# A change to a kernel

A Trainium2 kernel in raw Bass. Each change is traced through the code before it is run; then its result is given, and at the end why.

## The inputs

From the reference program:

~~~python
D_MODEL = 1024
BATCH = 1
SEQ = 256
DEPTH = 4
N_MIXERS = 3
N_LAYERS_A = (DEPTH + 2) // 3
N_LAYERS_B = (DEPTH + 1) // 3
N_LAYERS_C = DEPTH // 3
HEAD_DIM = 64
ROT_DIM = HEAD_DIM // 4
ROPE_THETA = 500000.0
NORM_EPS = 1e-6
NEG_INF = -1e30
Q_BLOCK = 128
DIFF_HEADS = D_MODEL // (2 * HEAD_DIM)
DIFF_QK_WIDTH = DIFF_HEADS * 2 * HEAD_DIM
DIFF_V_DIM = 2 * HEAD_DIM
DIFF_SUBLN_EPS = 1e-5
MOBA_HEADS = D_MODEL // HEAD_DIM
MOBA_BLOCK = 256
MOBA_TOPK = 3
NSA_HEADS = D_MODEL // HEAD_DIM
NSA_GROUPS = NSA_HEADS // 4
NSA_REP = NSA_HEADS // NSA_GROUPS
NSA_Q_BLOCK = 64
CMP_LEN = 32
CMP_STRIDE = 16
CMP_HIDDEN = 4 * HEAD_DIM
SLC_BLOCK = 64
SLC_TOPK = 16
WINDOW = 512
FORCED_SCORE = 1e9
NSA_KV_WIDTH = NSA_GROUPS * HEAD_DIM
NSA_IN_WIDTH = NSA_HEADS * HEAD_DIM + 6 * NSA_KV_WIDTH + 3 * NSA_HEADS
D_FF = 2816
DEPTH_2 = 2
RET_HEADS = D_MODEL // 128
RET_QK_DIM = 64
RET_V_DIM = 128
RET_QK = RET_HEADS * RET_QK_DIM
RET_V = RET_HEADS * RET_V_DIM
CHUNK = 128
N_MOD = 6
def setup_inputs(seed=0):
    out = dict(first_inputs(seed))
    for name, value in second_inputs(seed + 1).items():
        if name != "x":
            out[name + "_2"] = value
    return out
def setup_inputs(seed=0):
    import zlib
    import numpy as np
    out = dict(_drawn_inputs(seed))
    spreads = {}
    factors = {'b_ada_2': 8.0, 'norm1_2': 8.0, 'pool_scale_2': 8.0, 'norm2_2': 8.0, 'final_norm_2': 2.869}
    for name, (base, spread) in spreads.items():
        noise = np.random.default_rng([zlib.crc32(name.encode()), seed]).standard_normal(out[name].shape)
        drawn = base * np.exp(spread * noise) if base else spread * noise
        out[name] = jnp.asarray(drawn.astype(out[name].dtype))
    for name, factor in factors.items():
        out[name] = (out[name] * factor).astype(out[name].dtype)
    return out
~~~

## The kernel

This version passes the check below. Parts that the changes do not touch are left out, as marked.

~~~python
import math
from contextlib import ExitStack
import numpy as np
import concourse.bass as bass
from concourse import mybir
F32 = mybir.dt.float32
F32R = mybir.dt.float32r
BF16 = mybir.dt.bfloat16
ALU = mybir.AluOpType
ACT = mybir.ActivationFunctionType
AX = mybir.AxisListType
P = 128
D = 1024
S = 256
KC = D // P
# ... lines 16 to 26 left out
SCALE = 0.125
# ... lines 28 to 78 left out
NSA_BLOCKS = ((1024, 512), (1536, 512), (2048, 512), (0, 512), (2560, 48), (512, 512))
# ... lines 80 to 89 left out
        self.buf, self.turn, self.src, self.rows, self.free, self.after = i % 4, i // 4 + 1, src, rows, free, after
def build(nc, a, out, mods):
    ctx = ExitStack()
    with ctx:
# ... lines 94 to 102 left out
        def sb(name, shape, dt=F32):
            return take("sb", name, shape, dt)
        def stage_sb(name, shape, dt=F32):
# ... lines 106 to 112 left out
        XH = sb("XH", [P, KC, S], F32R)
        XL = sb("XL", [P, KC, S], F32R)
# ... lines 115 to 118 left out
        G = [sb(f"G{i}", [P, D]) for i in range(4)]
        M = sb("M", [P, 2, D])
        JUNK = sb("JUNK", [P, D], BF16)
        CST = sb("CST", [P, NSMALL])
        ST = sb("ST", [P, 128])
# ... lines 124 to 130 left out
        ps = ctx.enter_context(nc.psum_tensor("ps", [P, 8, 512], F32))
# ... lines 132 to 145 left out
        for st in steps:
# ... lines 147 to 150 left out
        def tile_ffn_in(w, jp, half, st):
            src = w[half * 512:(half + 1) * 512, :].rearrange("(c p) n -> p c n", p=P)
            loads = []
            for ch in ((0, 2), (2, 4)) if not plan else ((0, 4),):
                for gu in range(2):
                    def dst(r, gu=gu, ch=ch):
                        return r[:, :].rearrange("p (c g n) -> p c g n", c=4, g=2)[:, ch[0]:ch[1], gu, :]
# ... lines 158 to 165 stand in the diff
                    between(r0 // 256)
        def tile_cols(w, c0, nw, half, st, kind="w", what=None):
            plan.append(Tile(kind, [(lambda r: r[:, 0:4 * nw].rearrange("p (c n) -> p c n", c=4),
                                     w[half * 512:(half + 1) * 512, c0:c0 + nw].rearrange("(c p) n -> p c n", p=P))],
                             2 * nw, what, st))
        def tiles_proj(w, st):
            for c0, nw in blocks_of(WIDTH[st.kind]):
                tile_cols(w, c0, nw, 0, st)
                tile_cols(w, c0, nw, 1, st)
        def tiles_ffn(w_in, w_out, st):
# ... lines 176 to 184 left out
            tile_rows(w_out, st, lambda r: ada_at({0: (1, 0), 2: (1, 1), 4: (2, 0), 6: (2, 1)}, r))
        for st in steps:
            if st.kind == "ffn":
                tiles_ffn(a["ffn_w_in"][st.i, st.j], a["ffn_w_out"][st.i, st.j], st)
            elif st.kind == "ffn2":
                tiles_ffn(a["w_ffn_in_2"][st.i], a["w_ffn_out_2"][st.i], st)
# ... lines 191 to 197 stand in the diff
                    tile_cols(a["nsa_w_in"][st.j], c0, nw, 1, st)
                tile_rows(a["nsa_w_out"][st.j], st)
            else:
                tiles_proj(a[f"{st.kind}_w_in"][st.j], st)
                tile_rows(a[f"{st.kind}_w_out"][st.j], st)
# ... lines 203 to 213 left out
        def gains_at(n):
# ... lines 215 to 217 left out
            k2 = (n - st.w0) % 4
            return [GC[:, st.k % 2, 2 * k2 + c:2 * k2 + c + 1] for c in range(2)]
        for st in steps:
# ... lines 221 to 224 left out
        s_g = [sem(f"s_g{i}") for i in range(4)]
# ... lines 226 to 232 left out
        s_mixw = sem("s_mixw")
# ... lines 234 to 238 left out
        s_used = sem("s_used")
# ... lines 240 to 255 left out
        s_cp = sem("s_cp")
# ... lines 257 to 264 left out
        s_tn = sem("s_tn")
# ... lines 266 to 269 left out
        s_sc = sem("s_sc")
        s_ma = sem("s_ma")
# ... lines 272 to 280 left out
        s_mix = sem("s_mix")
        s_eq = sem("s_eq")
        s_ev = sem("s_ev")
        s_er = sem("s_er")
        s_ef = sem("s_ef")
        s_o = sem("s_o")
        s_of = sem("s_of")
        s_oh = sem("s_oh")
        s_ol = sem("s_ol")
# ... lines 290 to 315 left out
        s_pb = sem("s_pb")
        s_pl = sem("s_pl")
        s_pg = sem("s_pg")
        s_ph = sem("s_ph")
        s_pll = sem("s_pll")
        s_pe0 = sem("s_pe0")
        s_pd = sem("s_pd")
# ... lines 323 to 392 left out
        for st in steps:
# ... lines 394 to 400 left out
        for st in steps:
# ... lines 402 to 413 left out
                x["QT"] = stage_sb(f"QT{k}", [P, 8, S])
                x["KT"] = stage_sb(f"KT{k}", [P, 8, S])
                x["SB"] = stage_sb(f"SB{k}", [P, 3, 2, 384])
# ... lines 417 to 430 left out
                x["QT"] = stage_sb(f"QT{k}", [P, 8, S])
# ... lines 432 to 452 left out
                x["SB"] = stage_sb(f"SB{k}", [P, 3, 2, 384])
            else:
                x["VV"] = stage_sb(f"VV{k}", [P, 2, D])
                x["GW"] = stage_sb(f"GW{k}", [P, 2, D])
                x["GA"] = stage_sb(f"GA{k}", [P, 2, 2 * D])
                x["PI"] = stage_sb(f"PI{k}", [P, 2, 512])
                x["QT"] = stage_sb(f"QT{k}", [P, 4, S])
                x["KT"] = stage_sb(f"KT{k}", [P, 4, S])
                x["DEC"] = stage_sb(f"DEC{k}", [P, 8, 384])
                x["WG"] = stage_sb(f"WG{k}", [P, 4, P])
                x["PSC"] = stage_sb(f"PSC{k}", [P, 4])
# ... lines 464 to 466 left out
                x["SB"] = stage_sb(f"SB{k}", [P, 3, 2, 384])
                x["PL"] = stage_sb(f"PL{k}", [P, 4, S])
        pair = {"diff": 8, "moba": 8, "nsa": 16, "mix2": 4}
        soft = {"diff": 8, "moba": 8, "nsa": 16}
        signals = {
# ... lines 472 to 475 left out
            "rp": {"diff": 4, "moba": 4, "nsa": 5, "mix2": 2}, "rt": {"diff": 4, "moba": 4, "nsa": 5, "mix2": 2},
            "tb": {"diff": 4, "moba": 4, "nsa": 6, "mix2": 2}, "tn": {"diff": 8, "moba": 8, "nsa": 12, "mix2": 4},
            "mk": {"diff": 1, "moba": 1, "nsa": 1}, "lam": {"diff": 4}, "lex": {"diff": 1}, "sgn": {"diff": 1},
            "mixw": {"diff": 32, "mix2": 48},
            "sc": pair, "ma": {"mix2": 4}, "nm": soft, "ex": soft, "rc": soft,
            "cf": {"diff": 8}, "df": {"diff": 8, "nsa": 16}, "p1": {"nsa": 16}, "d0": {"nsa": 16}, "pf": soft, "pt": soft, "mix": pair,
            "eq": {"diff": 16, "mix2": 16}, "ev": {"diff": 8, "mix2": 4}, "er": {"diff": 8, "mix2": 4},
# ... lines 483 to 489 stand in the diff
        for st in steps:
            st.c = {name: before(st.k, per) for name, per in signals.items()}
        def bank_of(i):
# ... lines 493 to 507 left out
        def _(e):
            def rows_of_x(t):
                e.dma_start(H[:, t, :], a["x"][0, t * P:(t + 1) * P, :]).then_inc(s_h0[t], 16)
            def windows_of(st, h):
                if h == 0:
                    e.wait_ge(s_used, steps[st.k - 1].w1)
# ... lines 514 to 518 left out
                for t in range(2):
                    r0 = h * 1024 + t * 512
                    e.dma_start(st.t["TM"][:, t, 0:1024].rearrange("p (c n) -> p c n", c=4),
                                w[st.j, 1, r0:r0 + 512, :].rearrange("(c p) n -> p c n", p=P)).then_inc(s_cw, 16)
            rows_of_x(0)
            for t in plan:
# ... lines 525 to 530 left out
                for n, (dst, src) in enumerate(t.loads):
                    first = t.i == 0 and n < 2
                    e.dma_start(dst(RAW[t.buf]), src).then_inc(s_first if first else s_raw[t.buf], 16)
# ... lines 534 to 542 left out
        def _(e):
# ... lines 544 to 546 left out
            def turn(dst, srcs):
# ... lines 548 to 550 left out
            def flip(t, h, b, signal, rows=M):
                turn(ps[:, b, :], [rows[:, t, (4 * h + c) * P:(4 * h + c + 1) * P] for c in range(4)]).then_inc(signal, 1)
# ... lines 553 to 601 left out
            def later_block(st, n, nw, between=None, b=None):
                if b is None:
                    b = 2 * ((n + 1) % 2)
                if n >= 2:
                    e.wait_ge(s_cp, st.c["cp"] + n - 1)
                for k2 in range(4):
                    if between is not None:
                        between(k2)
                    w = st.w0 + 4 * n + k2
                    taken(w)
                    for t in range(2):
                        i = tokens_by(w, k2, t, b, nw, None, None)
                    i.then_inc(s_used, 1)
            def rows_by(w, th, tl, chunks, groups, ready, hook, end0):
                k0 = 0
                for size in groups:
                    for t in range(2):
                        for k in range(k0, k0 + size):
                            if t == 0:
                                taken(w + k)
                            s = (w + k) % NSPLIT
                            ready(k, t)
                            for x, qs in ((th, (HI, LO)), (tl, (HI,))):
                                for q in qs:
                                    for nh in range(2):
                                        i = e.matmul(ps[:, 4 + 2 * t + nh, :], x(k, t), q[s][:, nh * 512:nh * 512 + 512],
                                                     start=(k == 0 and q is HI and x is th),
                                                     stop=(k == chunks - 1 and x is tl))
                            if t == 1:
                                i.then_inc(s_used, 1)
                            elif k == chunks - 1:
                                i.then_inc(end0, 1)
                            hook(k, t)
                    k0 += size
            def no_hook(k, t):
# ... lines 637 to 681 left out
            def scores(st, i, q, k, decay=False, b=None):
                b = 2 * (i % 2) if b is None else b
                for j in range(2):
                    if decay:
                        ops = ((0, 256, k(j, 0, 128), q(j, 0, 256)), (256, 128, k(j, 128, 128), q(j, 128, 128)))
                    else:
                        ops = ((0, 128, q(j, 0, 128), k(j, 0, 128)), (128, 256, q(j, 128, 128), k(j, 0, 256)))
                    masked = not decay
                    for m, (c0, nw, x, y) in enumerate(ops):
                        o = e.matmul(ps[:, b + j, c0:c0 + nw], x, y, start=not (masked and m), stop=not masked,
                                     skip_group_check=masked)
                if masked:
                    IB, MB = st.t["IB"], st.t["MB"]
                    if i == 0:
                        e.wait_ge(s_mk, st.c["mk"] + 1)
                    for j in range(2):
                        for c0 in (0, 256):
                            o = e.matmul(ps[:, b + j, c0:c0 + P], IB[:, :], MB[:, :], start=False, stop=True,
                                         skip_group_check=True)
                o.then_inc(s_sc, 1)
# ... lines 702 to 704 left out
            def probs_turned(st, i, nj):
                SB = st.t["SB"]
# ... lines 707 to 711 left out
            def outputs(st, i, src, u, b, nj, dv, v):
                for j in range(nj):
                    for t in range(2):
                        for kt in range(t + 1):
                            c0 = (0, 128, 256)[t + kt]
                            o = e.matmul(ps[:, b, (t * nj + j) * dv:(t * nj + j + 1) * dv], src[:, u, j, c0:c0 + P],
                                         v(j, kt), start=(kt == 0), stop=(kt == t))
                o.then_inc(s_mix, 1)
            def outputs_by_columns(st, u, b, first, v):
                PT = st.t["PT"]
# ... lines 722 to 727 left out
            def rows_of_outputs(st, w, hook, end0):
                def ready(k, t):
                    if k % 4 == 0:
                        e.wait_ge(s_ol, st.c["ol"] + 2 * (k // 4) + t + 1)
                rows_by(w, lambda k, t: XH[:, k, t * P:(t + 1) * P], lambda k, t: XL[:, k, t * P:(t + 1) * P],
                        8, [4, 4], ready, hook, end0)
            def outputs_flipped(st, half, o):
                e.wait_ge(s_o, st.c["o"] + o)
                for t in range(2):
                    if half == 1:
                        e.wait_ge(s_ol, st.c["ol"] + t + 1)
                    flip(t, half, 2 * t + half, s_of)
            def turns_of_qk(st, n):
                TM = st.t["TM"]
                e.wait_ge(s_rt, st.c["rt"] + n + 1)
                turned_block(st, n, [TM[:, t, n * 512 + c * P:n * 512 + (c + 1) * P] for t in range(2) for c in range(4)])
            def pair_scores(st, i):
                QT, KT = st.t["QT"], st.t["KT"]
                scores(st, i, lambda j, c0, n: QT[64 * j:64 * j + 64, i, c0:c0 + n],
                       lambda j, c0, n: KT[64 * j:64 * j + 64, i, c0:c0 + n], False, bank_of(i))
# ... lines 748 to 755 left out
                def mixed(i):
                    e.wait_ge(s_pt, c["pt"] + i + 1)
                    if i >= 2:
                        e.wait_ge(s_o, c["o"] + (2 * (i - 1) if diff else i - 1))
                    outputs(st, i, st.t["PT"], i % 2, 6 + i % 2, nj, P if diff else 64, value(i))
# ... lines 761 to 795 left out
            def nsa(st):
                c, x = st.c, st.t
                TM, QT, KSW, DT, E, HS, HK, HV, KC, VB, PC, PTC = (x[v] for v in (
# ... lines 799 to 818 left out
                def value(u):
                    c0 = (1792, 2304)[u % 2] + (u // 4) * 64
# ... lines 821 to 870 left out
                def compressed_scores(half):
                    for p in range(4 * half, 4 * half + 4):
                        r0 = 32 * (p % 4)
# ... lines 874 to 909 left out
                def turned(u):
                    SB = x["SB"]
# ... lines 912 to 921 left out
                def mixed(u):
                    p = u // 2
                    e.wait_ge(s_pt, c["pt"] + u + 1)
                    e.wait_ge(s_p1, c["p1"] + u + 1)
                    if u == 0:
                        e.wait_ge(s_tn, c["tn"] + 12)
                    elif u == 2:
                        e.wait_ge(s_cc, 1)
                    elif u % 2 == 0 and p >= 2:
                        e.wait_ge(s_ol, c["ol"] + p - 1)
                    outputs_by_columns(st, u, 6 + p % 2, u % 2 == 0, value(u))
# ... lines 933 to 947 left out
                for u in range(17):
# ... lines 949 to 952 left out
                    if u < 14:
                        if u == 1:
                            e.wait_ge(s_cp, c["cp"] + 5)
# ... lines 956 to 976 left out
                def ready(k, t):
                    if (k, t) == (0, 0):
                        e.wait_ge(s_pt, c["pt"] + 15)
                        e.wait_ge(s_p1, c["p1"] + 15)
                        e.wait_ge(s_ol, c["ol"] + 4)
                    elif (k, t) == (0, 1):
                        e.wait_ge(s_ol, c["ol"] + 8)
                def hook(k, t):
                    if (k, t) == (0, 0):
                        mixed(15)
                        compressed(7)
                    last_hook(st, k, t, 8)
                rows_by(st.w0 + 24, lambda k, t: XH[:, k, t * P:(t + 1) * P], lambda k, t: XL[:, k, t * P:(t + 1) * P],
                        8, [4, 4], ready, hook, s_end0)
# ... lines 991 to 1048 stand in the diff
                    if k % 4 == 0:
                        e.wait_ge(s_wl, c["wl"] + 2 * t + k // 4 + 1)
                def second(k, t):
                    if (k, t) == (1, 0):
# ... lines 1053 to 1076 left out
        def _(e):
# ... lines 1078 to 1080 left out
            def split(upto):
                for n in range(made[0], min(upto, NS)):
                    t, h = split_of[n]
                    if t.i == 0:
                        e.wait_ge(s_raw[t.buf] if h else s_first, 32)
                    elif h == 0:
                        e.wait_ge(s_raw[t.buf], t.landed)
                    if n >= NSPLIT:
                        e.wait_ge(s_used, n - NSPLIT + 1)
                    g = gains_at(n)
                    if g is None:
                        e.activation(HI[n % NSPLIT][:, 0:t.width], RAW[t.buf][:, h * t.width:(h + 1) * t.width],
                                     ACT.Copy).then_inc(s_hi, 1)
# ... lines 1094 to 1102 left out
            def square(src, total, scale, signal):
                u = squares[0] % 2
                squares[0] += 1
                if squared[u] is not None:
                    e.wait_ge(*squared[u])
                signalled[signal.name] += 1
                squared[u] = (signal, signalled[signal.name])
                e.activation(JUNK[:, u * 512:u * 512 + src.shape[1]], src, ACT.Square, scale=scale,
                             accum_out=total).then_inc(signal, 1)
            def high(t, h, b, turned, n, signal):
                e.wait_ge(turned, n)
                e.activation(XH[:, 4 * h:4 * h + 4, t * P:(t + 1) * P], ps[:, b, :].rearrange("p (c n) -> p c n", n=P),
                             ACT.Copy).then_inc(signal, 1)
# ... lines 1116 to 1209 left out
            def turned_out(st, q, X, scale=1.0, b=4):
                e.wait_ge(s_tb, st.c["tb"] + q + 1)
                for t in range(2):
                    e.activation(X[:, :, t * P:(t + 1) * P], ps[:, b + t, :].rearrange("p (c n) -> p c n", n=P), ACT.Copy,
                                 scale=scale).then_inc(s_tn, 1)
# ... lines 1215 to 1217 left out
            def exps(st, i, b=None):
                c, X, NM, SM = st.c, st.t["SB"][:, i % 3], st.t["NM"], st.t["SM"]
# ... lines 1220 to 1234 left out
            def outputs_high(st, half):
                for t in range(2):
                    high(t, half, 2 * t + half, s_of, st.c["of"] + 2 * half + t + 1, s_oh)
# ... lines 1238 to 1241 left out
            def diff_or_moba(st):
                c, TM, QT, KT = st.c, st.t["TM"], st.t["QT"], st.t["KT"]
# ... lines 1244 to 1247 left out
                for n in range(6):
                    if n == 5:
                        split(st.w0 + 27)
                        exps(st, 0, bank_of(0))
                        if diff:
                            LS = st.t["LS"]
# ... lines 1254 to 1259 left out
                    if 1 <= n <= 4:
                        X, scale = (QT, SCALE) if n < 3 else (KT, 1.0)
                        turned_out(st, n - 1, X[:, 4 * ((n - 1) % 2):4 * ((n - 1) % 2) + 4, :], scale)
                def sums(i):
                    e.wait_ge(s_mix, c["mix"] + i + 1)
                    e.wait_ge(s_rc, c["rc"] + i + 1)
                    for t in range(2):
                        square(ps[:, 6 + i % 2, t * P:(t + 1) * P], ST[:, 32 + 6 * i + t:33 + 6 * i + t],
                               st.t["RC"][:, i, t, 0:1], s_eq)
# ... lines 1269 to 1279 left out
            def nsa(st):
                c, x = st.c, st.t
                TM, QT, KSW, XC, GS, HS, HK, HV, KC, PC, PTC, PT = (x[v] for v in (
# ... lines 1283 to 1286 left out
                def block_out(n):
                    c0, nw = NSA_BLOCKS[n]
# ... lines 1289 to 1337 left out
                def scores_copied(half):
                    e.wait_ge(s_cq, half + 1)
                    e.activation(x["CT"][:, half * S:half * S + S], ps[:, 6 + half, 0:S], ACT.Copy).then_inc(s_cr, 1)
# ... lines 1341 to 1353 left out
                def first_head(u):
                    e.wait_ge(s_pf, c["pf"] + u + 1)
                    if u >= 2:
                        e.wait_ge(s_mix, c["mix"] + u - 1)
                    e.activation(PT[:, u % 2, 0, :], ps[:, 2 if u == 15 else 4, 0:384], ACT.Copy).then_inc(s_pt, 1)
                def pair_high(p):
                    e.wait_ge(s_co, c["co"] + p + 1)
                    e.activation(XH[:, p, :], ps[:, 6 + p % 2, 0:S], ACT.Copy).then_inc(s_oh, 1)
# ... lines 1362 to 1382 left out
                split(st.w1 + 2)
            def mix2(st):
                c, x = st.c, st.t
# ... lines 1386 to 1392 stand in the diff
                        dst, func = TQ[:, n], ACT.Copy
                    elif n < 4:
                        dst, func = VV[:, :, (n - 2) * 512:(n - 1) * 512], ACT.Copy
                    elif n < 6:
                        dst, func = GW[:, :, (n - 4) * 512:(n - 3) * 512], ACT.Silu
                    elif n == 6:
                        dst, func = PI[:, :, :], ACT.Copy
                    else:
                        dst, func = GA[:, :, (n - 7) * 512:(n - 6) * 512], ACT.Sigmoid
# ... lines 1402 to 1421 stand in the diff
                split(st.w0 + 62)
                for h in range(2):
                    high(1, h, 2 + h, s_wf, c["wf"] + h + 3, s_wh)
# ... lines 1425 to 1430 left out
        def _(e):
            at = [0, 0]
            def split(upto):
                while at[0] < len(plan):
                    t = plan[at[0]]
                    if t.kind == "w":
# ... lines 1437 to 1441 left out
                        if g is None:
                            e.tensor_tensor(LO[n % NSPLIT][:, 0:w], RAW[t.buf][:, at[1] * w:(at[1] + 1) * w],
                                            HI[n % NSPLIT][:, 0:w].bitcast(F32), ALU.subtract).then_inc(s_lo, 1)
# ... lines 1445 to 1460 left out
            def ada_tile(t):
                q, half = t.what
                A = t.step.t["ACC"][:, q, :]
                if q == 0 and half == 0 and t.step.k > 0:
                    e.wait_ge(s_used, steps[t.step.k - 1].w1)
# ... lines 1466 to 1477 left out
            def low(t, h, b, made, n, signal):
                e.wait_ge(made, n)
                e.tensor_tensor(XL[:, 4 * h:4 * h + 4, t * P:(t + 1) * P], ps[:, b, :].rearrange("p (c n) -> p c n", n=P),
                                XH[:, 4 * h:4 * h + 4, t * P:(t + 1) * P].bitcast(F32), ALU.subtract).then_inc(signal, 1)
# ... lines 1482 to 1512 left out
            def modulated(b):
# ... lines 1514 to 1520 left out
                for t in range(2):
                    n0, n1, v2, r2 = stats_of(k, t)[4:8]
                    def beside(h):
# ... lines 1524 to 1637 left out
            def outputs_low(st, half):
                for t in range(2):
                    low(t, half, 2 * t + half, s_oh, st.c["oh"] + 2 * half + t + 1, s_ol)
# ... lines 1641 to 1649 left out
            def diff(st):
                c, x = st.c, st.t
                TM, SB, SM, RC, CF, LM, LS, SGN = (x[v] for v in ("TM", "SB", "SM", "RC", "CF", "LM", "LS", "SGN"))
# ... lines 1653 to 1669 left out
                def difference(i):
# ... lines 1671 to 1677 left out
                    X = SB[:, i % 3]
# ... lines 1679 to 1682 left out
                def in_place(i):
                    r = ST[:, 36 + 6 * i:38 + 6 * i]
                    e.wait_ge(s_er, c["er"] + i + 1)
                    e.tensor_tensor(r, r, RC[:, i, :, 0], ALU.mult).then_inc(s_ef, 1)
                    e.wait_ge(s_ef, c["ef"] + i + 1)
                    for t in range(2):
                        e.scalar_tensor_tensor(out=M[:, t, i * P:(i + 1) * P], in0=ps[:, 6 + i % 2, t * P:(t + 1) * P],
                                               scalar=r[:, t:t + 1], in1=SGN[:, :], op0=ALU.mult, op1=ALU.mult
                                               ).then_inc(s_o, 1)
# ... lines 1692 to 1707 left out
            def moba(st):
# ... lines 1709 to 1712 left out
                def in_place(i):
                    e.wait_ge(s_rc, c["rc"] + i + 1)
                    e.wait_ge(s_mix, c["mix"] + i + 1)
                    e.tensor_tensor(M[:, :, i * P:(i + 1) * P].rearrange("p t (h d) -> p t h d", d=64),
                                    ps[:, 6 + i % 2, 0:256].rearrange("p (t h d) -> p t h d", t=2, d=64),
                                    RC[:, i].unsqueeze(3).to_broadcast([P, 2, 2, 64]), ALU.mult).then_inc(s_o, 1)
# ... lines 1719 to 1732 left out
            def nsa(st):
                c, x = st.c, st.t
                TM, XC, E, KC, HV, VB, PC, MC, SC, CC, CG, PT, RC, GS, SB = (x[v] for v in (
# ... lines 1736 to 1740 left out
                def rotated(n):
                    c0, w = ((1024, 256), (1536, 256), (2048, 256), (0, 512), (512, 512))[n]
# ... lines 1743 to 1803 left out
                def less_maxima(h):
# ... lines 1805 to 1808 left out
                    e.tensor_tensor(pc, pc, mc.unsqueeze(3).to_broadcast([P, 2, 8, 15]), ALU.subtract).then_inc(s_cm, 1)
                def compressed_weights(h):
                    pc, sc, cc = PC[:, :, 8 * h:8 * h + 8, 0:15], SC[:, :, 8 * h:8 * h + 8], CC[:, :, 8 * h:8 * h + 8]
                    e.wait_ge(s_ce, h + 1)
                    e.tensor_reduce(sc, pc, AX.X, ALU.add).then_inc(s_cm, 1)
                    e.wait_ge(s_cm, 6 * h + 4)
                    e.reciprocal(cc, sc).then_inc(s_cm, 1)
                    e.wait_ge(s_cm, 6 * h + 5)
                    e.tensor_tensor(cc, cc, GS[:, :, 8 * h:8 * h + 8, 0], ALU.mult).then_inc(s_cg2, 1)
                    e.wait_ge(s_cg2, h + 1)
                    e.tensor_tensor(pc, pc, cc.unsqueeze(3).to_broadcast([P, 2, 8, 15]), ALU.mult).then_inc(s_cm, 1)
# ... lines 1820 to 1849 left out
                pair_low(7)
                split(st.w1 + 2)
            def mix2(st):
# ... lines 1853 to 1870 stand in the diff
                        e.wait_ge(s_pe0, c["pe0"] + 1)
                    else:
# ... lines 1873 to 1900 stand in the diff
                        e.wait_ge(s_pe0, c["pe0"] + 2)
                    else:
                        e.wait_ge(s_used, st.w0 + 56)
                    for h in range(2):
                        m = part(M[:, t, :], h)
                        e.tensor_tensor(m, GA[:, t, h * 512:(h + 1) * 512], ps[:, 4 + 2 * t + h, :], ALU.mult
# ... lines 1907 to 1914 stand in the diff
                    low(0, h, h, s_wh, c["wh"] + h + 1, s_wl)
                gated(1)
                split(st.w0 + 62)
                for h in range(2):
                    low(1, h, 2 + h, s_wh, c["wh"] + h + 3, s_wl)
# ... lines 1920 to 1926 left out
        def _(e):
            e.memset(NH[:, :], -0.5).then_inc(s_const, 1)
            e.memset(ONE[:, :], 1.0).then_inc(s_const, 1)
            def load(g):
# ... lines 1931 to 1934 left out
                e.dma_start(G[g.buf][:, :], g.src).then_inc(s_g[g.buf], 16)
            def columns(b):
                if b.k >= 2:
                    e.wait_ge(s_used, steps[b.k - 1].w0)
# ... lines 1939 to 1981 left out
            def ffn(st):
                ROW = st.t["ROW"]
                load_for(bounds[st.k + 1])
                if st.ada:
# ... lines 1986 to 1989 left out
                    for q, (l, blk) in enumerate(st.ada):
                        e.wait_ge(s_row, st.c["row"] + q + 1)
                        e.dma_start(mods[l:l + 1, blk * 512:(blk + 1) * 512], ROW[32 * q:32 * q + 1, :]).then_inc(s_mods, 16)
            def outputs_roots(st, width, eps, at, pairs):
                for i in range(pairs):
                    ss, v, r = (ST[:, at + 3 * width * i + j * width:at + 3 * width * i + (j + 1) * width] for j in range(3))
                    e.wait_ge(s_eq, st.c["eq"] + width * (i + 1))
                    e.tensor_scalar(v, ss, 1.0 / P, eps, ALU.mult, ALU.add).then_inc(s_ev, 1)
                    e.wait_ge(s_ev, st.c["ev"] + i + 1)
                    e.tensor_tensor(r, v, NH[:, 0:width], ALU.pow).then_inc(s_er, 1)
            def diff(st):
                load_for(bounds[st.k + 1])
                phase(st)
                e.dma_start(st.t["SGN"][:, :], a["diff_subln"][st.j, :].partition_broadcast(P)).then_inc(s_mixw, 16)
                e.dma_start(st.t["LM"][:, :, :].rearrange("p a b -> p (a b)"),
                            a["diff_lambda"][st.j].rearrange("a b -> (a b)").partition_broadcast(P)).then_inc(s_mixw, 16)
# ... lines 2006 to 2008 left out
            def nsa(st):
                TM, DT = st.t["TM"], st.t["DT"]
# ... lines 2011 to 2019 left out
                SB, CG = st.t["SB"], st.t["CG"]
# ... lines 2021 to 2026 left out
            def mix2(st):
                x = st.t
                for g in st.bands:
                    load(g)
                phase(st)
                e.dma_start(x["DEC"][:, :, :].rearrange("p h n -> p (h n)"), a["decay"]).then_inc(s_mixw, 16)
# ... lines 2033 to 2040 stand in the diff
            e.dma_start(CS[:, :], a["c_2"][0, :].rearrange("(k p) -> p k", p=P), allow_slow_non_contiguous=True
                        ).then_inc(s_c, 16)
            for u in range(2):
                e.dma_start(W2D[:, :, u, :], a["nsa_cmp_w2"][0, 0].rearrange("(c p) d -> p c d", p=P)).then_inc(s_nw, 16)
# ... lines 2045 to 2078 left out
~~~

## The check

Each version is built for the chip and then run in the instruction-level simulator with its race detector on. The run must end, and the outputs must be finite and agree with the reference within bounds. A version can fail by a data race, a semaphore race, a deadlock, NaN or inf, wrong values, a read of memory that it has not written, or a refusal by the build. The simulator fills memory that was never written with NaN and refuses most reads of bytes that still belong to an earlier tile.

## Change 1, to the kernel above

~~~diff
--- before.py
+++ after.py
@@ -158,8 +158,8 @@
                     c0 = gu * FF + jp * 256
                     loads.append((dst, src[:, ch[0]:ch[1], c0:c0 + 256]))
             plan.append(Tile("w", loads, HW, None, st))
-        def tile_rows(w, st, between=None):
-            for r0 in range(0, w.shape[0], 256):
+        def tile_rows(w, st, between=None, first=0):
+            for r0 in [(first + r) % w.shape[0] for r in range(0, w.shape[0], 256)]:
                 plan.append(Tile("w", [(lambda r: r[:, :].rearrange("p (c n) -> p c n", c=2),
                                         w[r0:r0 + 256, :].rearrange("(c p) n -> p c n", p=P))], HW, None, st))
                 if between is not None:
@@ -191,7 +191,7 @@
             elif st.kind == "mix2":
                 tiles_proj(a["w_in_2"][st.i], st)
                 for name in ("w_pool_o_2", "w_ret_o_2", "w_out_2"):
-                    tile_rows(a[name][st.i], st)
+                    tile_rows(a[name][st.i], st, None, 512 if name == "w_ret_o_2" else 0)
             elif st.kind == "nsa":
                 for c0, nw in NSA_BLOCKS:
                     tile_cols(a["nsa_w_in"][st.j], c0, nw, 0, st)
@@ -483,7 +483,7 @@
             "ef": {"diff": 8}, "o": {"diff": 16, "moba": 8, "mix2": 16}, "cg": {"nsa": 16}, "co": {"nsa": 8},
             "of": {"diff": 4, "moba": 4, "mix2": 4}, "oh": {"diff": 4, "moba": 4, "nsa": 8, "mix2": 4},
             "ol": {"diff": 4, "moba": 4, "nsa": 8, "mix2": 4},
-            "pb": {"mix2": 4}, "pl": {"mix2": 4}, "pg": {"mix2": 4}, "ph": {"mix2": 4}, "pll": {"mix2": 4},
+            "pb": {"mix2": 4}, "pl": {"mix2": 2}, "pg": {"mix2": 4}, "ph": {"mix2": 4}, "pll": {"mix2": 4},
             "pe0": {"mix2": 2}, "pd": {"mix2": 2}, "gt": {"mix2": 4}, "gm": {"mix2": 4},
             "wf": {"mix2": 4}, "wh": {"mix2": 4}, "wl": {"mix2": 4},
         }
@@ -991,58 +991,96 @@
             def mix2(st):
                 c, x = st.c, st.t
                 TQ, QT, KT, VV, PI, PL, WG = (x[v] for v in ("TQ", "QT", "KT", "VV", "PI", "PL", "WG"))
+                def pair_scores(i):
+                    scores(st, i, lambda j, c0, n: QT[64 * j:64 * j + 64, i, c0:c0 + n],
+                           lambda j, c0, n: KT[64 * j:64 * j + 64, i, c0:c0 + n], True, 6 if i else 4)
+                def pair_outputs(i):
+                    e.wait_ge(s_ma, c["ma"] + i + 1)
+                    outputs(st, i, x["SB"], i % 3, 4 + i % 2, 2, P, lambda j, kt: VV[:, kt, (2 * i + j) * P:(2 * i + j + 1) * P])
+                def bands():
+                    e.wait_ge(s_cp, c["cp"] + 7)
+                    e.wait_ge(s_ma, c["ma"] + 4)
+                    for g in range(4):
+                        band = st.bands[g // 2]
+                        if g % 2 == 0:
+                            e.wait_ge(s_g[band.buf], 16 * band.turn)
+                        bd = G[band.buf][:, (g % 2) * 512:(g % 2) * 512 + 512]
+                        c0 = (g % 2) * S
+                        e.matmul(ps[:, 6 + g // 2, c0:c0 + 256], PI[:, 0, g * P:(g + 1) * P], bd[:, 0:256], start=True, stop=False)
+                        e.matmul(ps[:, 6 + g // 2, c0 + 128:c0 + 256], PI[:, 1, g * P:(g + 1) * P], bd[:, 384:512],
+                                 start=False, stop=True).then_inc(s_pb, 1)
+                def by_groups():
+                    e.wait_ge(s_o, c["o"] + 16)
+                    for g in range(4):
+                        if g % 2 == 0:
+                            e.wait_ge(s_pl, c["pl"] + g // 2 + 1)
+                        e.matmul(ps[:, 4 + g // 2, (g % 2) * S:(g % 2) * S + S], WG[:, g, :], PL[:, g],
+                                 start=True, stop=True).then_inc(s_pg, 1)
+                def flips_of_pairs(half, b):
+                    for t in range(2):
+                        flip(t, half, b + t, s_of)
+                def beside_blocks(n):
+                    def between(k2):
+                        if (n, k2) == (4, 1):
+                            e.wait_ge(s_tn, c["tn"] + 4)
+                            e.wait_ge(s_mixw, c["mixw"] + 48)
+                            pair_scores(0)
+                        elif (n, k2) == (4, 3):
+                            pair_scores(1)
+                        elif (n, k2) == (5, 1):
+                            e.wait_ge(s_cp, c["cp"] + 4)
+                            pair_outputs(0)
+                        elif (n, k2) == (5, 2):
+                            e.wait_ge(s_ma, c["ma"] + 2)
+                            pair_scores(2)
+                        elif (n, k2) == (5, 3):
+                            pair_outputs(1)
+                        elif (n, k2) == (6, 1):
+                            e.wait_ge(s_ma, c["ma"] + 3)
+                            pair_scores(3)
+                        elif (n, k2) == (6, 3):
+                            e.wait_ge(s_o, c["o"] + 4)
+                            pair_outputs(2)
+                        elif (n, k2) == (7, 1):
+                            e.wait_ge(s_o, c["o"] + 8)
+                            pair_outputs(3)
+                        elif (n, k2) == (7, 3):
+                            bands()
+                        elif (n, k2) == (8, 2):
+                            by_groups()
+                        elif (n, k2) == (10, 2):
+                            e.wait_ge(s_cp, c["cp"] + 10)
+                            flips_of_pairs(1, 0)
+                    return between if n >= 4 else None
                 for n in range(11):
                     if n == 0:
                         first_block(st, 512)
                     else:
-                        later_block(st, n, 512)
+                        later_block(st, n, 512, beside_blocks(n))
                     if 1 <= n <= 2:
                         e.wait_ge(s_rt, c["rt"] + n)
                         turned_block(st, n - 1, [TQ[:, n - 1, t, q * P:(q + 1) * P] for t in range(2) for q in range(4)])
-                e.wait_ge(s_cp, c["cp"] + 11)
-                e.wait_ge(s_tn, c["tn"] + 4)
-                for g in range(4):
-                    band = st.bands[g // 2]
-                    if g % 2 == 0:
-                        e.wait_ge(s_g[band.buf], 16 * band.turn)
-                    bd = G[band.buf][:, (g % 2) * 512:(g % 2) * 512 + 512]
-                    e.matmul(ps[:, 4 + g, 0:256], PI[:, 0, g * P:(g + 1) * P], bd[:, 0:256], start=True, stop=False)
-                    e.matmul(ps[:, 4 + g, 128:256], PI[:, 1, g * P:(g + 1) * P], bd[:, 384:512],
-                             start=False, stop=True).then_inc(s_pb, 1)
-                e.wait_ge(s_mixw, c["mixw"] + 48)
-                for g in range(4):
-                    e.wait_ge(s_pl, c["pl"] + g + 1)
-                    e.matmul(ps[:, g, 0:256], WG[:, g, :], PL[:, g], start=True, stop=True).then_inc(s_pg, 1)
                 def pooled(k, t):
                     if k == 0 and t == 0:
                         e.wait_ge(s_pll, c["pll"] + 4)
+                def beside_pooled(k, t):
+                    if (k, t) == (1, 0):
+                        e.wait_ge(s_cp, c["cp"] + 11)
+                        flips_of_pairs(0, 2)
                 rows_by(st.w0 + 44, lambda k, t: XH[:, k, t * P:(t + 1) * P], lambda k, t: XL[:, k, t * P:(t + 1) * P],
-                        4, [4], pooled, no_hook, s_pe0)
-                def row(X, i):
-                    return lambda j, c0, n: X[64 * j:64 * j + 64, i, c0:c0 + n]
-                def mixed(i):
-                    e.wait_ge(s_ma, c["ma"] + i + 1)
-                    if i % 2 == 0:
-                        e.wait_ge(s_pd, c["pd"] + i // 2 + 1)
-                    outputs(st, i, x["SB"], i % 3, 4 + i, 2, P, lambda j, kt: VV[:, kt, (2 * i + j) * P:(2 * i + j + 1) * P])
-                for i in range(2):
-                    scores(st, i, row(QT, i), row(KT, i), True)
-                for i in range(4):
-                    if i + 2 < 4:
-                        e.wait_ge(s_ma, c["ma"] + i + 1)
-                        scores(st, i + 2, row(QT, i + 2), row(KT, i + 2), True)
-                    if i >= 1:
-                        mixed(i - 1)
-                mixed(3)
-                outputs_flipped(st, 0, 8)
+                        4, [4], pooled, beside_pooled, s_pe0)
+                def turned_pairs(k, t):
+                    if k == 0:
+                        e.wait_ge(s_pd, c["pd"] + t + 1)
+                    if k % 4 == 0:
+                        e.wait_ge(s_ol, c["ol"] + 2 * (k // 4) + t + 1)
                 def beside(k, t):
-                    if (k, t) == (3, 0):
-                        outputs_flipped(st, 1, 16)
                     if (k, t) == (6, 1):
                         for h in range(2):
                             e.wait_ge(s_gm, c["gm"] + h + 1)
                             flip(0, h, h, s_wf)
-                rows_of_outputs(st, st.w0 + 48, beside, s_pe0)
+                rows_by(st.w0 + 48, lambda k, t: XH[:, (k + 4) % 8, t * P:(t + 1) * P],
+                        lambda k, t: XL[:, (k + 4) % 8, t * P:(t + 1) * P], 8, [4, 4], turned_pairs, beside, s_pe0)
                 def both(k, t):
                     if k == 0 and t == 0:
                         e.wait_ge(s_gt, c["gt"] + 2)
@@ -1386,7 +1424,33 @@
                 TQ, QT, KT, VV, GW, PI, GA, PL, PSC = (x[v] for v in ("TQ", "QT", "KT", "VV", "GW", "PI", "GA", "PL", "PSC"))
                 phase(st)
                 second_rows(st)
+                def sums(i):
+                    e.wait_ge(s_mix, c["mix"] + i + 1)
+                    for q in range(4):
+                        square(ps[:, 4 + i % 2, q * P:(q + 1) * P], ST[:, 32 + 12 * i + q:33 + 12 * i + q], 1.0, s_eq)
                 for n in range(11):
+                    if n == 5:
+                        for i in range(2):
+                            split(st.w0 + 26 + 2 * i)
+                            sums(i)
+                    elif n == 6:
+                        split(st.w0 + 32)
+                        sums(2)
+                    elif n == 7:
+                        split(st.w0 + 34)
+                        sums(3)
+                        split(st.w0 + 36)
+                        for g in range(2):
+                            e.wait_ge(s_pb, c["pb"] + 2 * g + 2)
+                            e.activation(PL[:, 2 * g:2 * g + 2, :].rearrange("p g n -> p (g n)"), ps[:, 6 + g, :], ACT.Copy
+                                         ).then_inc(s_pl, 1)
+                    elif n == 10:
+                        split(st.w0 + 47)
+                        e.wait_ge(s_used, st.w0 + 42)
+                        for g in range(4):
+                            e.wait_ge(s_pg, c["pg"] + 2 * (g // 2) + 2)
+                            e.activation(XH[:, g, :], ps[:, 4 + g // 2, (g % 2) * S:(g % 2) * S + S], ACT.Copy,
+                                         scale=PSC[:, g:g + 1]).then_inc(s_ph, 1)
                     if n >= 1:
                         split(st.w0 + 4 * n + 9)
                     if n < 2:
@@ -1402,20 +1466,12 @@
                     copy_out(st, n, dst, 2 * ((n + 1) % 2), 512, func)
                     if 1 <= n <= 2:
                         turned_out(st, n - 1, (QT, KT)[n - 1][:, :, :])
-                for g in range(4):
-                    e.wait_ge(s_pb, c["pb"] + g + 1)
-                    e.activation(PL[:, g], ps[:, 4 + g, 0:256], ACT.Copy).then_inc(s_pl, 1)
-                for g in range(4):
-                    e.wait_ge(s_pg, c["pg"] + g + 1)
-                    e.activation(XH[:, g, :], ps[:, g, 0:256], ACT.Copy, scale=PSC[:, g:g + 1]).then_inc(s_ph, 1)
                 split(st.w0 + 50)
-                for i in range(4):
-                    e.wait_ge(s_mix, c["mix"] + i + 1)
-                    for q in range(4):
-                        square(ps[:, 4 + i, q * P:(q + 1) * P], ST[:, 32 + 12 * i + q:33 + 12 * i + q], 1.0, s_eq)
-                outputs_high(st, 0)
-                split(st.w0 + 54)
-                outputs_high(st, 1)
+                for t in range(2):
+                    high(t, 1, t, s_of, c["of"] + t + 1, s_oh)
+                e.wait_ge(s_used, st.w0 + 48)
+                for t in range(2):
+                    high(t, 0, 2 + t, s_of, c["of"] + t + 3, s_oh)
                 split(st.w0 + 58)
                 for h in range(2):
                     high(0, h, h, s_wf, c["wf"] + h + 1, s_wh)
@@ -1853,18 +1909,57 @@
                 c, x = st.c, st.t
                 TQ, SB, DEC, PSC, GW, GA = (x[v] for v in ("TQ", "SB", "DEC", "PSC", "GW", "GA"))
                 second_rows(st)
+                def decayed(i):
+                    e.wait_ge(s_sc, c["sc"] + i + 1)
+                    if i == 0:
+                        e.wait_ge(s_mixw, c["mixw"] + 48)
+                    if i == 3:
+                        e.wait_ge(s_mix, c["mix"] + 1)
+                    b = 6 if i else 4
+                    e.tensor_tensor(SB[:, i % 3], ps[:, b:b + 2, 0:384], DEC[:, 2 * i:2 * i + 2, :], ALU.mult
+                                    ).then_inc(s_ma, 1)
+                def in_place(i):
+                    r = ST[:, 40 + 12 * i:44 + 12 * i]
+                    e.wait_ge(s_er, c["er"] + i + 1)
+                    if i % 2 == 0:
+                        e.wait_ge(s_cp, c["cp"] + 5 + i // 2)
+                    for q in range(4):
+                        t, h = q // 2, 2 * i + q % 2
+                        e.scalar_tensor_tensor(out=M[:, t, h * P:(h + 1) * P], in0=ps[:, 4 + i % 2, q * P:(q + 1) * P],
+                                               scalar=r[:, q:q + 1], in1=GW[:, t, h * P:(h + 1) * P],
+                                               op0=ALU.mult, op1=ALU.mult).then_inc(s_o, 1)
                 for n in range(11):
+                    if n == 4:
+                        for i in range(2):
+                            split(st.w0 + 22 + 2 * i)
+                            decayed(i)
+                    elif n == 5:
+                        split(st.w0 + 27)
+                        decayed(2)
+                        in_place(0)
+                    elif n == 6:
+                        split(st.w0 + 30)
+                        in_place(1)
+                        decayed(3)
+                    elif n == 7:
+                        split(st.w0 + 34)
+                        in_place(2)
+                        split(st.w0 + 35)
+                        in_place(3)
+                    elif n == 10:
+                        split(st.w0 + 47)
+                        for g in range(4):
+                            e.wait_ge(s_ph, c["ph"] + 2 * (g // 2) + 2)
+                            e.scalar_tensor_tensor(out=XL[:, g, :], in0=ps[:, 4 + g // 2, (g % 2) * S:(g % 2) * S + S],
+                                                   scalar=PSC[:, g:g + 1], in1=XH[:, g, :].bitcast(F32),
+                                                   op0=ALU.mult, op1=ALU.subtract).then_inc(s_pll, 1)
                     if n >= 1:
                         split(st.w0 + 4 * n + 9)
                     if n < 2:
                         rotate(st, n, TQ[:, n].rearrange("p t (h d) -> p t h d", d=64), 32, cst("c32"), cst("s32"))
-                e.wait_ge(s_mixw, c["mixw"] + 48)
-                for g in range(4):
-                    e.wait_ge(s_ph, c["ph"] + g + 1)
-                    e.scalar_tensor_tensor(out=XL[:, g, :], in0=ps[:, g, 0:256], scalar=PSC[:, g:g + 1],
-                                           in1=XH[:, g, :].bitcast(F32), op0=ALU.mult, op1=ALU.subtract
-                                           ).then_inc(s_pll, 1)
                 split(st.w0 + 50)
+                for t in range(2):
+                    low(t, 1, t, s_oh, c["oh"] + t + 1, s_ol)
                 e.wait_ge(s_cp, c["cp"] + 11)
                 for t in range(2):
                     if t == 0:
@@ -1873,28 +1968,8 @@
                         e.wait_ge(s_used, st.w0 + 48)
                     ga = GA[:, t, D:2 * D].rearrange("p (a b) -> p a b", a=2)
                     e.tensor_tensor(ga, ga, ps[:, 4 + 2 * t:6 + 2 * t, :], ALU.mult).then_inc(s_pd, 1)
-                def decayed(i):
-                    e.wait_ge(s_sc, c["sc"] + i + 1)
-                    if i == 3:
-                        e.wait_ge(s_mix, c["mix"] + 1)
-                    b = 2 * (i % 2)
-                    e.tensor_tensor(SB[:, i % 3], ps[:, b:b + 2, 0:384], DEC[:, 2 * i:2 * i + 2, :], ALU.mult
-                                    ).then_inc(s_ma, 1)
-                def in_place(i):
-                    r = ST[:, 40 + 12 * i:44 + 12 * i]
-                    e.wait_ge(s_er, c["er"] + i + 1)
-                    for q in range(4):
-                        t, h = q // 2, 2 * i + q % 2
-                        e.scalar_tensor_tensor(out=M[:, t, h * P:(h + 1) * P], in0=ps[:, 4 + i, q * P:(q + 1) * P],
-                                               scalar=r[:, q:q + 1], in1=GW[:, t, h * P:(h + 1) * P],
-                                               op0=ALU.mult, op1=ALU.mult).then_inc(s_o, 1)
-                for i in range(4):
-                    decayed(i)
-                for i in range(2):
-                    in_place(i)
-                outputs_low(st, 0)
-                for i in range(2, 4):
-                    in_place(i)
+                for t in range(2):
+                    low(t, 0, 2 + t, s_oh, c["oh"] + t + 3, s_ol)
                 def gated(t):
                     if t == 0:
                         e.wait_ge(s_pd, c["pd"] + 2)
@@ -1907,8 +1982,6 @@
                                         ).then_inc(s_gt, 1)
                         e.wait_ge(s_gt, c["gt"] + 2 * t + h + 1)
                         e.tensor_tensor(m, m, GA[:, t, D + h * 512:D + (h + 1) * 512], ALU.add).then_inc(s_gm, 1)
-                split(st.w0 + 54)
-                outputs_low(st, 1)
                 split(st.w0 + 58)
                 gated(0)
                 for h in range(2):
@@ -2033,8 +2106,8 @@
                 e.dma_start(x["WG"][:, :, :], a["w_pool_grp_2"][st.i].rearrange("g i o -> i g o")).then_inc(s_mixw, 16)
                 e.dma_start(x["PSC"][:, :], a["pool_scale_2"][st.i].rearrange("(g o) -> o g", g=4),
                             allow_slow_non_contiguous=True).then_inc(s_mixw, 16)
+                outputs_roots(st, 4, 1e-6, 32, 4)
                 load_for(bounds[st.k + 1])
-                outputs_roots(st, 4, 1e-6, 32, 4)
             columns(bounds[0])
             e.wait_ge(s_const, 2)
             folded(bounds[0])
~~~

### Trace

1. Hunks in order.
- `tile_rows` gains `first`, which rotates the row order.
- `w_ret_o_2` uses `first=512`.
- Signal `pl` drops from 4 to 2 for mix2.
- PE mix2: scores, outputs, bands, group matmuls and flips move into hooks between weight chunks (banks 4-7, then 0-3); the ret product reads `XH[:, (k + 4) % 8]`.
- ACT mix2: `sums`, PL copies and pool XH writes move into n = 5, 6, 7, 10; the highs are reordered.
- DVE mix2: `decayed`, `in_place` and the pool XL writes move into n = 4 to 7 and 10; the lows are reordered.
- Pool queue: `outputs_roots` now precedes `load_for`.

2. Row order. For 1024 rows and first 512, r0 = 512, 768, 0, 256. Chunks 48..51 hold rows 512-1023 and 52..55 hold rows 0-511. The product pairs k=0 with c=4, k=3 with c=7, k=4 with c=0. They agree. Other callers have first 0, so `between(r0 // 256)` sees the old sequence.

3. How much split depth is available? `NSPLIT` is in lines left out, but the old code bounds it. ACT ran `split(st.w0 + 49)` before `copy_out` of n=10, and chunk 48 needs s_used of w0+49-NSPLIT. PE waited for cp+11 with only 44 chunks used. The old version passed, so NSPLIT is at least 5. Below, 5 is taken as the worst case and counts are relative to w0.

4. Scores 0 and 1. At (4,1) PE waits tn+4 and mixw+48, then writes banks 4,5, which `turned_out` read; tn+4 is its last read. Score 1 at (4,3) writes banks 6,7. Blocks use `2*((n+1)%2)` and its neighbour, banks 0-3, so open accumulation is untouched. With decay both pieces have start=True; the second clears bits of the bank, not data, and the first piece is already complete. DVE at n=4 runs `split(22)`, `decayed(0)`, `split(24)`, `decayed(1)`. Chunk 23 needs 19 used; PE stops at (5,1) with 21 used. It closes.

5. Block 5. (5,1) waits cp+4 (copies 0..3, so VV is complete) and ma+1, then writes bank 4, which `decayed(0)` has released. (5,2) waits ma+2 and writes 6,7. (5,3) writes bank 5. ACT at n=5 needs `split(26)`: chunk 25 needs 21 used, available at (5,1). `sums(0)` gets mix+1; `split(28)` needs 23; `sums(1)` gets mix+2. The Pool queue turns eq+4 into er+1. The moved `outputs_roots` cannot be held by `load_for`, and `load_for` prepares the next bound.

6. Block 6. (6,1) waits ma+3. DVE has `split(27)` first; HI 26 needs 22 used, while PE has 25. `decayed(2)` writes SB slot 2. `in_place(0)` waits er+1 and cp+5, so block 4's GW half exists. (6,3) waits o+4 before reusing bank 4; er+1 came after ACT's squares, so both readers are finished. DVE n=6: `split(30)`, `in_place(1)` under the same cp+5, then `decayed(3)` into slot 0, guarded by `s_mix` +1.

7. Block 7. Can (7,1) and ACT block each other? PE wants o+8, which needs HI 29, produced in ACT's n=6 `split(32)`. Chunk 29 needs 25 used, and chunk 31 needs 27; PE has 29. ma+4 follows from score 3 at (6,1). At (7,3) `bands` waits cp+7; ACT reaches that copy after `sums(2)` and `split(33)`, needing 28 against 31. Next come `split(34)`, `sums(3)`, `split(36)` (needs 31), then the PL copies.

8. Bands and groups. Two bands share bank 6 or 7. Band 0 finishes its accumulating matmul before band 1's start=True, so no open partial sum loses its bits, by the zero-region rule of the Trainium skill's PSUM page. ma+4 frees these banks. ACT waits pb of 2g+2 before reading all 512 columns, signals pl twice, and `by_groups` waits pl 1 and 2; the table says 2. At (8,2), o+16 frees banks 4,5. DVE reaches it through `split(35)`; HI 34 needs 30 used, PE has 34.

9. RAW depth. Four buffers hold two chunks each, so ACT's chunk 35 in buffer turn 17 needs LO 26,27. DVE did `split(27)` and then `split(29)` at n=5. Chunk 31 needs LO 22,23, done by `split(24)`. No loop appears.

10. Pool operands at n=10. ACT waits s_used w0+42. Chunk k2 carries c = 2k2 and 2k2+1, as `2 * k2 + c` in `gains_at` shows, so chunks 40,41 are the last readers of XH[0:4] and XL[0:4]. `split(47)` needs 42, also available. DVE reads bank 4 only after ph+2 and bank 5 after ph+4, so ACT and DVE never share a bank here. PSC is ordered through PE's mixw wait and s_pg, and DVE waits mixw itself.

11. Flips. Half 1 at (10,2) goes to banks 0,1 after cp+10, block 9's copy. Could `high(t, 1, ...)` overwrite XH[4:8] before chunks 42,43 read it? `s_of` alone precedes those chunks, but ACT executes `copy_out` of n=10 first, which must await block 10's matmuls; its body is left out. `low` follows oh. Half 0 flips to banks 2,3 after cp+11. M's heads 4-7 and 0-3 are all covered by o+16. Earlier PE transposes of M are ahead of s_mix in order.

12. Pool product. It holds 44 used at (1,0) while waiting cp+11; ACT's `split(49)` needs 44. Banks 4,5 were released by pll+4, banks 6,7 by pl. High half 0 writes XH[0:4] after s_used w0+48, when the pool product has ended.

13. Ret product. It waits pd+t+1 for its banks, then ol 1,2 (half 1) for k=0 and ol 3,4 (half 0) for k=4; the signal order in ACT and DVE is half 1 then half 0. Chunks 50,51 come from `split(58)`, which follows high and low of half 0; those depend on the pool product only. Chunk 57 needs 53 used, reached at (4,1); (6,1) waits gm with 55 used, so DVE's `split(58)` passes. `gated` overwrites M after pe0+2, later than both flips. Banks 0,1 at (6,1) were read by `low` before gm.

14. Weighing. No fault is found. The riskiest access is the pool write into XH[0:4] while block 10 still runs, closed by `e.wait_ge(s_used, st.w0 + 42)`. The split depth at cp+11 is the bound the old code already met. Unseen lines such as the `load` waits for the bands leave some doubt. The forecast is a pass.

Verdict before the run: it passes the check (chance of passing: 85 in 100).

### Result

The version passed the check. It also gave the right result on a Trainium2 chip.

## Why change 1 passed

A near version deadlocked:

~~~text
DeadlockException: Deadlock detected!
simulate(): machine quiescent with 6 timeline(s) still parked — deadlock:
  Core 0: DVE waits for PL, PL waits for PE, PE waits for DVE.
  Core 0: DVE is stuck at I-25240 (EventSemaphore, just before kernel.py:1922): s_er (Sem168) is 16 and must be >= 17. PL I-26623 (TensorTensor, kernel.py:2065) would add 1, but comes 4 instructions after I-26616, where PL is stuck; 7 more instructions would add to it.
[cut]
~~~

From that version to this one (the hunks that bear on the fault; 4 others are left out):

~~~diff
--- before.py
+++ after.py
@@ -2100,6 +2107,6 @@
                 e.dma_start(x["PSC"][:, :], a["pool_scale_2"][st.i].rearrange("(g o) -> o g", g=4),
                             allow_slow_non_contiguous=True).then_inc(s_mixw, 16)
+                outputs_roots(st, 4, 1e-6, 32, 4)
                 load_for(bounds[st.k + 1])
-                outputs_roots(st, 4, 1e-6, 32, 4)
             columns(bounds[0])
             e.wait_ge(s_const, 2)
~~~

The easiest place to break was the Pool queue in `mix2`. It issues loads and also computes the roots that release DVE. In the passing version `outputs_roots(st, 4, 1e-6, 32, 4)` stands before `load_for(bounds[st.k + 1])`; the near version had them reversed.

The message shows the cost. DVE parks on `s_er` at 16, needing 17. The 16 fits two diff layers of 8, so this is the first `in_place(0)` of the first mix2 layer. The missing increment, Pool's I-26623, is 4 instructions behind the stuck I-26616. That I-26616 belongs to `load_for` is likely: its body is left out, and the message says only that PL waits for PE. PE then waits for DVE, likely on `s_o` or a weight split.

The rule is in-order issue on one queue: the PSUM page calls these queues strict FIFO, and the message counts by position. The older kernel could keep `load_for` first because PE ran all eleven blocks and the pool product without needing a root. Now `e.wait_ge(s_o, c["o"] + 4)` stands inside block 6, so PE needs a root before it can reach a later point.

The splits before each `sums` and `decayed` also hold by count; what they alone prevent is not run.

The trace in hindsight. Step 5 decided it: "cannot be held by load_for" names the swap that the near run tests, though in one clause and without following the cycle.

Step 9 is false in "buffer turn 17": chunk 35 is in tile 17 counted from the layer's first, and the turn is `i // 4 + 1`, which would be 5 if the layer's first tile were number 0. Its LO counts (26, 27 and 22, 23) stand. The split counts in steps 3 to 13 recount correctly.

Step 3 took the least `NSPLIT`, 5, from the old code's waits, since the constant is left out. Step 9 rested on left-out refill rules, step 11 on the left-out `copy_out` body and on earlier readers of M. The result settles those doubts for this version.

To carry over. When work that needs a result from the Pool queue is moved earlier on PE, check that no wait ahead of that result on the Pool queue needs PE to get past the new waiting point.
